# A change to a kernel

A Trainium2 kernel in Tile. Each change is traced through the code before it is run; then its result is given, and at the end why.

## The inputs

From the reference program:

~~~python
D_MODEL = 1024
BATCH = 1
SEQ = 128
DEPTH = 2
DEC_BATCH = 1
DEC_SEQ = 512
PAST_LEN = 128
GRID_W = 64
HEAD_DIM = 64
N_HEADS_NA = 8
N_HEADS_RWKV = 8
N_HEADS_DIFF = 8
D_NA = N_HEADS_NA * HEAD_DIM
D_RWKV = N_HEADS_RWKV * HEAD_DIM
D_DIFF = N_HEADS_DIFF * 2 * HEAD_DIM
NA_KH = 8
NA_KW = 16
DECAY_LORA = 64
ICL_LORA = 64
GATE_LORA = 128
P_RWKV = 3 * D_RWKV + DECAY_LORA + ICL_LORA + GATE_LORA
P_EVEN = 3 * D_NA + P_RWKV
RWKV_SPLITS = (D_RWKV, 2 * D_RWKV, 3 * D_RWKV, 3 * D_RWKV + DECAY_LORA, 3 * D_RWKV + DECAY_LORA + ICL_LORA)
D_FF = -(-(8 * D_MODEL) // (3 * 256)) * 256
N_EVEN = (DEPTH + 1) // 2
N_ODD = DEPTH // 2
Q_BLOCK = 128
ROPE_F = HEAD_DIM // 4
ROPE_BASE = 10000.0
NORM_EPS = 1e-6
GN_EPS = 64e-5
kernel_name = "hybrid_diffusion_na_rwkv7_diffattn_step"
~~~

The reference program's inputs, by name, type and shape:

~~~text
x_prompt: float32 [1, 128, 1024]
x_sample: float32 [1, 512, 1024]
c: float32 [1, 1024]
cache_na_k: float32 [1, 1, 128, 8, 64]
cache_na_v: float32 [1, 1, 128, 8, 64]
state_rwkv: float32 [1, 1, 2, 8, 64, 64]
cache_diff_k: float32 [1, 1, 128, 8, 128]
cache_diff_v: float32 [1, 1, 128, 8, 128]
c_ctx: float32 [1024]
w_ada: float32 [2, 1024, 6144]
b_ada: float32 [2, 6144]
norm_mix: float32 [2, 1024]
norm_ffn: float32 [2, 1024]
norm_final: float32 [1024]
w_in_even: float32 [1, 1024, 3328]
w_out_even: float32 [1, 1024, 1024]
na_rpb: float32 [1, 8, 15, 31]
rw_mu: float32 [1, 2, 1792]
rw_w0: float32 [1, 2, 512]
rw_w2: float32 [1, 2, 64, 512]
rw_a0: float32 [1, 2, 512]
rw_a2: float32 [1, 2, 64, 512]
rw_kk: float32 [1, 512]
rw_ka: float32 [1, 512]
rw_bonus: float32 [1, 2, 8, 64]
rw_g2: float32 [1, 128, 512]
rw_lnw: float32 [1, 512]
rw_lnb: float32 [1, 512]
w_qkv_diff: float32 [1, 1024, 3072]
w_out_diff: float32 [1, 1024, 1024]
diff_lam_q: float32 [1, 2, 64]
diff_lam_k: float32 [1, 2, 64]
diff_subln: float32 [1, 128]
ffn_w1: float32 [2, 1024, 2816]
ffn_w3: float32 [2, 1024, 2816]
ffn_w2: float32 [2, 2816, 1024]
~~~

## The kernel

This version passes the check below. Parts that the changes do not touch are left out, as marked.

~~~python
import math
from contextlib import ExitStack
import numpy as np
import concourse.bass as bass
import concourse.tile as tile
from concourse import mybir
from concourse._compat import with_exitstack
F32 = mybir.dt.float32
F32R = mybir.dt.float32r
I32 = mybir.dt.int32
AF = mybir.ActivationFunctionType
ALU = mybir.AluOpType
AX = mybir.AxisListType
PSUM = bass.MemoryType.PSUM
P = 128
D = 1024
KT = D // P
TS = 512
TP = 128
T = TS + TP
HT = T // 2
GW = 64
NFF = 22
HFF = NFF // 2
NCH = T // 64
LAST = 4
NTN = 8
NTD = 8
NWS = 3
LB = 1
LC = 1
WMAX = KT * P
NEG = -1.0e30
NORM_EPS = 1e-6
GN_EPS = 64e-5
LAM_INIT = 0.8 - 0.6 * math.exp(-0.3 * 1)
CDEC = math.exp(-0.5)
RPW = 64
NA_TILES = ((0, 2), (0, 3), (1, 3), (2, 2))
NA_KIND = (0, 1, 1, 2)
NA_COFF = (16, 0, 0, 0)
NA_MW = (256, 384, 256)
NA_MO = (0, 256, 640)
SMALL = {}
_o = 0
for _n, _w in (("norm", 40), ("bada", 96), ("mu", 28), ("w0", 8), ("a0", 8), ("kk", 4), ("ka", 4),
               ("lnw", 4), ("lnb", 4), ("bon", 8), ("c", 16), ("sub", 1)):
    SMALL[_n] = (_o, _w)
    _o += _w
NSMALL = _o
CONST = {}
# ... lines 52 to 56 left out
NCONST = _o
NKEEP = CONST["ind8"][0]
def bc(ap, pos, n):
    l = [list(x) for x in ap.ap]
    l.insert(pos, [0, n])
    return bass.AP(ap.tensor, ap.offset, l)
@with_exitstack
def tile_backbone(ctx: ExitStack, tc: tile.TileContext, I, O, stop=99):
    nc = tc.nc
    V, A, G, PE, SY = nc.vector, nc.scalar, nc.gpsimd, nc.tensor, nc.sync
    const = ctx.enter_context(tc.tile_pool(name="const", bufs=1))
    SM = ctx.enter_context(tc.tile_pool(name="SM", bufs=4))
    uid = [0]
    def nm(s):
        uid[0] += 1
        return f"{s}{uid[0]}"
    cur = {"lo": V}
    def unit(shape, dt=F32, name="u"):
        return cur["u"].tile(shape, dt, tag="u", name=nm(name))
    def tmp(shape, dt=F32, name="t", pool=None):
        return (pool or cur["t"]).tile(shape, dt, tag="t", name=nm(name))
    def dbg(name, ap):
        if name in O:
            SY.dma_start(O[name], ap)
    small = const.tile([P, NSMALL], F32, name="small")
    SY.dma_start(small, I["small"])
    cst = const.tile([P, NKEEP], F32, name="cst")
    SY.dma_start(cst, I["const"][:, 0:NKEEP])
    def sv(n):
        o, w = SMALL[n]
        return small[:, o:o + w]
    def cv(n):
        o, w = CONST[n]
        return cst[:, o:o + w] if o < NKEEP else cur["cst"][:, o - NKEEP:o - NKEEP + w]
    ident, e0, gm = cv("ident"), cv("e0"), cv("gm")
    ones32 = const.tile([P, 32], F32, name="ones32")
    G.memset(ones32, 1.0)
    ada = [const.tile([P, 48, 2], F32, name="ada0"), const.tile([P, 48, 2], F32, name="ada1")]
    gsc = const.tile([P, 4, KT, 2], F32, name="gsc")
    def ps1(pool, name="ps"):
        return pool.tile([P, 512], F32, tag="ps", name=nm(name))
    def ps2(pool, name="pp"):
        return pool.tile([P, 2, 512], F32, tag="pp", name=nm(name))
    def pair(pool, name="pr"):
        return [ps1(pool, name), ps1(pool, name)]
    def hv(ap, h):
        return ap[:, HT * h:HT * h + HT]
    cs = const.tile([P, KT, 32], F32, name="cs")
    G.memset(cs, 0.0)
    A.activation(cs[:, :, 0:2], sv("c").rearrange("p (k s) -> p k s", s=2), AF.Silu)
    def ada_chunk(l, n, pool, tp=None):
        pa = ps1(pool, "pa")
        wts = []
        for k in range(KT):
            w = tmp([P, 512], name="wa", pool=tp)
            SY.dma_start(w, I["w_ada"][l, n, :, k, :])
            wts.append(w)
        for hi in range(2):
            for g in range(4):
                k = g + 4 * hi
                PE.matmul(pa[32 * g:32 * g + 32, :], lhsT=cs[:, k, :], rhs=wts[k],
                          start=hi == 0, stop=hi == 1, skip_group_check=True)
        sb = tmp([P, 512], name="adas", pool=tp)
        A.copy(sb, pa)
        pt = ps1(pool, "pt")
        for j in range(4):
            PE.transpose(pt[:, 128 * j:128 * j + 128], sb[:, 128 * j:128 * j + 128], ident)
        V.tensor_reduce(out=ada[l][:, 4 * n:4 * n + 4, :],
                        in_=pt.rearrange("p (j g m) -> p j m g", j=4, g=4)[:, :, 0:2, :], axis=AX.X, op=ALU.add)
        b = sv("bada")[:, 48 * l + 4 * n:48 * l + 4 * n + 4]
        V.tensor_tensor(ada[l][:, 4 * n:4 * n + 4, :], ada[l][:, 4 * n:4 * n + 4, :], bc(b, 2, 2), ALU.add)
    def ada_gain(l, which):
        i = 2 * l + which
        g = sv("norm")[:, 8 * i:8 * i + 8]
        V.scalar_tensor_tensor(out=gsc[:, i], in0=ada[l][:, 24 * which + 8:24 * which + 16, :], scalar=1.0,
                               in1=bc(g, 2, 2), op0=ALU.add, op1=ALU.mult)
    def rsqrt4(pss, eps, scale, floor=None, np_=P, ng=4, pool=None):
        pool = pool or SM
        m = pool.tile([P, 160], F32, tag="rm", name=nm("rm"), bufs=1)[0:np_]
        if floor is not None:
            V.tensor_scalar_max(m, pss, floor)
        else:
            V.tensor_scalar(m, pss, scale, eps, op0=ALU.mult, op1=ALU.add)
        s = pool.tile([P, 160], F32, tag="rs", name=nm("rs"), bufs=1)[0:np_]
        V.tensor_scalar(s.bitcast(I32), m.bitcast(I32), -0.5, float(0x5F3759DF), op0=ALU.mult, op1=ALU.add)
        t = pool.tile([P, 160], F32, tag="rt", name=nm("rt"), bufs=1)[0:np_]
        for _ in range(3):
            V.tensor_tensor(t, s, s, ALU.mult)
            V.scalar_tensor_tensor(out=t, in0=t, scalar=-0.5, in1=m, op0=ALU.mult, op1=ALU.mult)
            V.scalar_tensor_tensor(out=s, in0=t, scalar=1.5, in1=s, op0=ALU.add, op1=ALU.mult)
        r4 = (tmp([P, T], name="r4").rearrange("p (a b) -> p a b", a=4) if pool is not SM else
              SM.tile([P, 4, 160], F32, tag="r4", name=nm("r4"), bufs=1))[0:np_, 0:ng]
        V.tensor_tensor(r4, bc(s, 1, ng), bc(gm[0:np_, 0:ng], 2, 160), ALU.mult)
        return r4.rearrange("p a b -> p (a b)")
    def norm_apply(xs, pr, i, shift):
        hh, hl = [], []
        for u in range(KT // 2):
            a = unit([P, 2, T], F32R, "hh")
            b = unit([P, 2, T], F32R, "hl")
            for j in range(2):
# ... lines 157 to 161 left out
                for s, (c0, c1) in enumerate(((0, TS), (TS, T))):
                    A.activation(hf[:, c0:c1], t[:, c0:c1], AF.Identity, scale=gsc[:, i, k, s:s + 1],
                                 bias=shift[:, k, s:s + 1])
                A.copy(a[:, j], hf)
                V.tensor_sub(b[:, j], hf, a[:, j])
                hh.append(a[:, j])
                hl.append(b[:, j])
        return hh, hl
    AHEAD = [0]
    fill = [None]
    class later:
        def __enter__(self):
            if fill[0] is not None:
                self.at = tc.cur_priority
                tc.cur_priority = fill[0]
        def __exit__(self, *a):
            if fill[0] is not None:
                fill[0] = tc.cur_priority
                tc.cur_priority = self.at
    def load_w(src, kn, cols):
        at = tc.cur_priority
        tc.cur_priority = max(0, at - AHEAD[0])
        raw = cur["wr"].tile([P, kn * cols], F32, tag="wr", name=nm("wr"))
        n = kn * cols
        SY.dma_start(raw[:, 0:n], src)
        wh = cur["ws"].tile([P, kn * cols], F32R, tag="wh", name=nm("wh"))
        wl = cur["ws"].tile([P, kn * cols], F32R, tag="wl", name=nm("wl"))
        A.copy(wh[:, 0:n], raw[:, 0:n])
        cur["lo"].tensor_tensor(wl[:, 0:n], raw[:, 0:n], wh[:, 0:n], ALU.subtract)
        tc.cur_priority = at
        return (wh[:, 0:n].rearrange("p (k c) -> p k c", k=kn), wl[:, 0:n].rearrange("p (k c) -> p k c", k=kn))
    def psum(tag):
        if tag in "at":
            return [cur["p"].tile([P, 512], F32, tag=tag, name=nm("ps")) for _ in range(2)]
        pr = cur["p"].tile([P, 2, 512], F32, tag=tag, name=nm("pp"))
        return [pr[:, 0], pr[:, 1]]
    def one(tag="t"):
        return cur["p"].tile([P, 512], F32, tag=tag, name=nm("ps"))
    rot = [0]
    def turn():
        rot[0] += 1
        return "sast"[rot[0] % 4]
    def proj(ws, hh, hl, pp, halves=(0, 1)):
        kn = len(hh)
        wk = [(wh[:, j, :], wl[:, j, :]) for wh, wl in ws for j in range(wh.shape[1])]
        for h in halves:
            for k, (wh, wl) in enumerate(wk):
                for wi, (wt, ht) in enumerate(((wh, hh[k]), (wh, hl[k]), (wl, hh[k]))):
                    with later():
                        PE.matmul(pp[h][:, 0:HT], lhsT=wt, rhs=ht[:, HT * h:HT * h + HT],
                                  start=k == 0 and wi == 0, stop=k == kn - 1 and wi == 2)
        return pp
    def resid(xk, pp, gate, m, halves=(0, 1), nx=None):
        for h in halves:
            for s, (c0, c1) in enumerate(((0, TS), (TS, T))):
                a, b = max(c0, HT * h), min(c1, HT * h + HT)
                if a < b:
                    V.scalar_tensor_tensor(out=xk[:, a:b], in0=pp[h][:, a - HT * h:b - HT * h], scalar=gate[:, m, s:s + 1],
                                           in1=xk[:, a:b], op0=ALU.mult, op1=ALU.add)
            if nx is not None:
                nx.add(m, h)
    def split(src):
        hs, ls = [], []
        for i, t in enumerate(src):
            if i % 2 == 0:
                a = unit([P, 2, T], F32R, "sh")
                b = unit([P, 2, T], F32R, "sl")
            A.copy(a[:, i % 2], t)
            V.tensor_sub(b[:, i % 2], t, a[:, i % 2])
            hs.append(a[:, i % 2])
            ls.append(b[:, i % 2])
        return hs, ls
    class Norm:
        def __init__(self, xs):
            self.xs, self.acc, self.n = xs, {}, {0: 0, 1: 0}
        def add(self, k, h):
            x = self.xs[k][:, HT * h:HT * h + HT]
            if self.n[h] == 0:
                self.acc[h] = cur["ac"].tile([P, HT], F32, tag="acc", name=nm("acc"))
                A.activation(self.acc[h], x, AF.Square)
            else:
                sq = tmp([P, T], name="sq")[:, 0:HT]
                A.activation(sq, x, AF.Square)
                V.tensor_tensor(self.acc[h], self.acc[h], sq, ALU.add)
            self.n[h] += 1
        def rms(self, h):
            assert self.n[h] == KT
            acc = self.acc[h]
            pss = one()
            for j in range(2):
                PE.matmul(pss[32 * j:32 * j + 32, 0:160], lhsT=ones32, rhs=acc[:, 160 * j:160 * j + 160],
                          start=True, stop=True, skip_group_check=True)
            r2 = rsqrt4(pss[0:64, 0:160], NORM_EPS, 1.0 / D, np_=64, ng=2)
            pr = one()
            PE.matmul(pr[:, 0:HT], lhsT=e0[0:64], rhs=r2, start=True, stop=True)
            return pr[:, 0:HT]
    class HNorm(Norm):
        def __init__(self, xs, i, shift):
            super().__init__(xs)
            self.i, self.shift, self.hh, self.hl = i, shift, [], []
        def done(self, h):
            pr = self.rms(h)
            c = slice(HT * h, HT * h + HT)
            for k in range(KT):
                if h == 0:
                    if k % 2 == 0:
                        a, b = unit([P, 2, T], F32R, "hh"), unit([P, 2, T], F32R, "hl")
                    self.hh.append(a[:, k % 2])
                    self.hl.append(b[:, k % 2])
                t = tmp([P, T], name="xn")[:, 0:HT]
                V.tensor_tensor(t, self.xs[k][:, c], pr, ALU.mult)
                hf = tmp([P, T], name="hf")[:, 0:HT]
                for s, (c0, c1) in enumerate(((0, TS), (TS, T))):
                    b0, b1 = max(c0, HT * h) - HT * h, min(c1, HT * h + HT) - HT * h
                    if b0 < b1:
                        A.activation(hf[:, b0:b1], t[:, b0:b1], AF.Identity, scale=gsc[:, self.i, k, s:s + 1],
                                     bias=self.shift[:, k, s:s + 1])
                A.copy(self.hh[k][:, c], hf)
                V.tensor_sub(self.hl[k][:, c], hf, self.hh[k][:, c])
    def load_x(pool=None):
        xs = []
        for u in range(KT // 2):
            x = unit([P, 2, T], name="x") if pool is None else pool.tile([P, 2, T], F32, tag="x", name=nm("x"))
            SY.dma_start(x, I["xT"][:, 2 * u:2 * u + 2, :])
            xs += [x[:, 0], x[:, 1]]
        return xs
    def sumsq(xs):
        acc = tmp([P, T], name="acc")
        for k in range(KT):
            if k == 0:
                A.activation(acc, xs[k], AF.Square)
            else:
                sq = tmp([P, T], name="sq")
                A.activation(sq, xs[k], AF.Square)
                V.tensor_tensor(acc, acc, sq, ALU.add)
        return acc
    def norm_bcast(acc, pp):
        pss = ps2(pp, "pss")
        for j in range(4):
            PE.matmul(pss[32 * j:32 * j + 32, 0, 0:160], lhsT=ones32, rhs=acc[:, 160 * j:160 * j + 160],
                      start=True, stop=True, skip_group_check=True)
        r4 = rsqrt4(pss[:, 0, 0:160], NORM_EPS, 1.0 / D)
        pr = ps2(pp, "pr")
        for h in range(2):
            PE.matmul(pr[:, h, 0:HT], lhsT=e0, rhs=r4[:, HT * h:HT * h + HT], start=True, stop=True)
        return pr
    def ffn(l, hh, hl, xs, nx):
        gate = ada[l][:, 40:48, :]
        with tc.tile_pool(name=f"xf{l}", bufs=6, reuse_waits="tile") as X:
            for half in range(2):
                gh, gl = [], []
                for f in range(HFF):
                    ft = half * HFF + f
                    p1 = proj([load_w(I["w1"][l, ft], KT, 128)], hh, hl, psum("s"))
                    p3 = proj([load_w(I["w3"][l, ft], KT, 128)], hh, hl, psum("at"[f % 2]))
                    s1 = tmp([P, T], name="s1")
                    if f % 2 == 0:
                        ga = X.tile([P, 2, T], F32R, tag="g", name=nm("gh"))
                        gb = unit([P, 2, T], F32R, "gl")
                    for h in range(2):
                        A.activation(hv(s1, h), p1[h][:, 0:HT], AF.Silu)
                        V.tensor_tensor(hv(s1, h), hv(s1, h), p3[h][:, 0:HT], ALU.mult)
                    A.copy(ga[:, f % 2], s1)
                    V.tensor_sub(gb[:, f % 2], s1, ga[:, f % 2])
                    gh.append(ga[:, f % 2])
                    gl.append(gb[:, f % 2])
                def down(m, halves):
                    w2 = I["w2"][l, half, m]
                    pm = proj([load_w(w2[:, 0:6 * P], 6, 128), load_w(w2[:, 6 * P:], HFF - 6, 128)], gh, gl, psum(turn()),
                              halves)
                    resid(xs[m], pm, gate, m, halves, nx if half == 1 else None)
                if half == 0:
                    for m in range(KT):
                        down(m, (0, 1))
            for m in range(KT - LAST):
                down(m, (0, 1))
            for h in range(2):
                for m in range(KT - LAST, KT):
                    down(m, (h,))
                nx.done(h)
    du = tc.dram_tile([4, 4, P, T], F32, name="du")
    dn = tc.dram_tile([3, 4, P, T], F32, name="dn")
    do = tc.dram_tile([8, P, T], F32, name="do")
    def rpool(st, name, bufs, **kw):
        return st.enter_context(tc.tile_pool(name=name, bufs=bufs, side="right", reuse_waits="tile", **kw))
    def lpool(st, name, bufs, **kw):
        return st.enter_context(tc.tile_pool(name=name, bufs=bufs, reuse_waits="tile", **kw))
    def prio(n):
        tc.cur_priority = n
    with tc.tile_pool(name="c0", bufs=1) as c0:
        rst = ExitStack()
        UA = rpool(rst, "UA", 8)
        cur["u"] = UA
        with ExitStack() as st:
# ... lines 356 to 359 left out
            WA = lpool(st, "WAi", 18)
# ... lines 361 to 368 left out
        cur["cst"] = c0.tile([P, NCONST - NKEEP], F32, name="cst2")
# ... lines 370 to 372 left out
        muc = c0.tile([P, 14], F32, name="muc")
        V.tensor_tensor(muc, mu[:, 0], mu[:, 1], ALU.add)
        V.tensor_scalar(muc, muc, -1.0, 1.0, op0=ALU.mult, op1=ALU.add)
        w0h = c0.tile([P, 8], F32, name="w0h")
        V.tensor_scalar_mul(w0h, sv("w0"), 0.5)
        a0h = c0.tile([P, 8], F32, name="a0h")
        V.tensor_scalar_mul(a0h, sv("a0"), 0.5)
        kac = c0.tile([P, 4], F32, name="kac")
        V.tensor_scalar(kac, sv("ka"), -1.0, 1.0, op0=ALU.mult, op1=ALU.add)
        w2a2 = c0.tile([P, 2, 512], F32, name="w2a2")
        SY.dma_start(w2a2, I["w2a2"])
        g2 = c0.tile([P, 512], F32, name="g2")
        SY.dma_start(g2, I["g2"])
        zt = c0.tile([P, T], F32, name="zt")
        G.memset(zt, 1.0)
        G.memset(zt.rearrange("p (c t) -> p c t", t=64)[:, :, 0], 0.0)
        lora = c0.tile([P, T], F32, name="lora")
        glo = c0.tile([P, T], F32, name="glo")
        lst = ExitStack()
        R = lpool(lst, "rw", 1)
        TE = lpool(lst, "TE", 4)
        TM = lpool(lst, "TM", 2)
        TG = lpool(lst, "TG", 3)
# ... lines 396 to 401 left out
        RS = rpool(rst, "RSa", 1)
        def halves(src):
            return [load_w(src[:, 512 * i:512 * i + 512], 4, 128) for i in range(2)]
        def half_proj(ws, h):
            ps = ps1(pp, "pj")
            k = 0
            for wh, wl in ws:
                for j in range(wh.shape[1]):
                    for wi, (wt, ht) in enumerate(((wh, hh[k]), (wh, hl[k]), (wl, hh[k]))):
                        with later():
                            PE.matmul(ps[:, 0:HT], lhsT=wt[:, j, :], rhs=ht[:, HT * h:HT * h + HT],
                                      start=k == 0 and wi == 0, stop=k == KT - 1 and wi == 2)
                    k += 1
            return ps
# ... lines 416 to 453 left out
        def rv_proj(i, t0, p):
            rv = tmp([P, T], name="rv")
            yield from rw_proj(t0 + p, rv)
            G.dma_start(du[i, p], rv)
        def g_proj():
            yield from rw_proj(13, glo)
            A.activation(glo, glo, AF.Tanh, scale=0.5)
            V.tensor_scalar(glo, glo, 0.5, 0.5, op0=ALU.mult, op1=ALU.add)
        def qk_proj(which, p):
            t = tmp([P, T], name="qk")
            ws = halves(I["w_in_qk"][4 * which + p])
            for h in range(2):
                A.copy(hv(t, h), half_proj(ws, h)[:, 0:HT])
                if h == 0:
                    yield 3.2
            G.dma_start(dn[which, p], t)
            if which >= 1:
                G.dma_start(O["na_kT" if which == 1 else "na_vT"][p], t[:, TS:T])
            yield 3.2
        def proj_units():
            seq = [(g_proj,), (kkrv_proj, 1), (kkrv_proj, 2), (kkrv_proj, 3)]
            seq += [(qk_proj, w, p) for p in range(4) for w in range(3)]
            for f_, *args in seq:
                yield from f_(*args)
        def run(gen):
            for _ in gen:
                pass
# ... lines 481 to 492 left out
        def c64(ap):
            return ap.rearrange("p (c t) -> p c t", t=64)
        def role(tag, shape, bufs):
            return R.tile(shape, F32, tag=tag, name=nm(tag), bufs=bufs)
        alt = [None]
        def role2(p, tag, shape, bufs):
            return R.tile(shape, F32, tag=tag, name=nm(tag), bufs=bufs)
        def cps(tag, bufs):
            return qc.tile([P, 512], F32, tag=tag, name=nm(tag), bufs=bufs)
        def rev(ap):
            l = [list(x) for x in ap.ap]
            st_, n = l[-1]
            l[-1] = [-st_, n]
            return bass.AP(ap.tensor, ap.offset + st_ * (n - 1), l)
        BXB = 3
        mk = cv("mk")
        HS = [slice(0, 64), slice(64, 128)]
        OWN = HS
        OTH = [HS[1], HS[0]]
        St = [[c0.tile([P, 2, P], F32, name=nm("S")) for _ in range(2)] for _ in range(2)]
# ... lines 513 to 515 left out
        def chunk(d, i):
            return i if d == 0 else (i + 2) % NCH
# ... lines 518 to 619 left out
        def mid(p, x):
            Am, scr2 = x["Am"], x["scr2"]
            SY.dma_start(St[0][0], I["s0"][:, p].rearrange("d k v -> k d v"))
            MT = role("MT", [P, 2, NCH, 64], 1)
            UV = {}
# ... lines 625 to 641 left out
            AXV = role("BX", [P, NCH, P], BXB)
# ... lines 643 to 657 left out
            MF = tmp([P, 2 * NCH, 32], name="MF", pool=TM)
            MTv = MT.rearrange("p h c t -> p (h c) t")
            FR = [slice(0, 32), slice(64, 96)]
            GR = [slice(32, 64), slice(96, 128)]
# ... lines 662 to 746 left out
            def gps():
                return [cps("c", 2), cps("c", 2)]
# ... lines 749 to 785 left out
        def open_b():
            rst.close()
            N = rpool(rst, "na", 1)
            TN = rpool(rst, "TN", NTN)
            TD = rpool(rst, "TD", NTD)
            qn = rpool(rst, "qn", 2, space=PSUM)
            qa = rpool(rst, "qa", 1, space=PSUM)
            return N, TN, TD, qn, qa
        def dense_b(N, TN, TD, qn, qa):
            nam = N.tile([P, 896], F32, name="nam")
            SY.dma_start(nam, I["na_mask"])
            z128 = N.tile([P, P], F32, name="z128")
            G.memset(z128, 0.0)
            def softmax_rows(sps, bm, n):
                s = tmp([P, 512], name="s", pool=TN)
                mx = SM.tile([P, 2], F32, tag="mx", name=nm("mx"), bufs=8)
                V.tensor_tensor_reduce(out=s[:, 0:n], in0=sps, in1=bm, scale=-0.125, scalar=1.0e38, op0=ALU.add,
                                       op1=ALU.min, accum_out=mx[:, 0:1])
                sm = SM.tile([P, 2], F32, tag="sm", name=nm("sm"), bufs=8)
                A.activation(s[:, 0:n], s[:, 0:n], AF.Exp, scale=-1.0, bias=mx[:, 0:1], accum_out=sm[:, 0:1])
                V.reciprocal(sm[:, 1:2], sm[:, 0:1])
                V.tensor_scalar_mul(s[:, 0:n], s[:, 0:n], sm[:, 1:2])
                return s, n
            def turn_rows(s, n):
                pt = ps1(qn, "pt")
                for i in range(n // 128):
                    PE.transpose(pt[:, 128 * i:128 * i + 128], s[:, 128 * i:128 * i + 128], ident)
                st = tmp([P, 512], name="st", pool=TN)
                A.copy(st[:, 0:n], pt[:, 0:n])
                return st
            def na_pair(p):
                q, k, vf = [N.tile([P, T], F32, tag=f"nqk{i}", name=nm("nqk"), bufs=2) for i in range(3)]
                for i, x in enumerate((q, k, vf)):
                    SY.dma_start(x, dn[i, p])
                vv = N.tile([P, 6, P], F32, tag="nv", name=nm("nv"), bufs=2)
# ... lines 821 to 827 left out
                ck = N.tile([P, P], F32, tag="nck", name=nm("nck"), bufs=2)
# ... lines 829 to 831 left out
                for hh_ in range(2):
                    h = 2 * p + hh_
                    bt = N.tile([P, 8, 48], F32, tag="bt", name=nm("bt"))
# ... lines 835 to 837 left out
                    for kd in range(3):
                        nk = NA_MW[kd]
                        bm = N.tile([P, 128 + nk], F32, tag=f"bm{kd}{hh_}", name=nm("bm"), bufs=1)
# ... lines 841 to 847 left out
                def stage_a(b):
                    out = []
                    if b < 4:
                        t0, nt = NA_TILES[b]
                        nk = 128 * nt
                    for hh_ in range(2):
                        hs = slice(64 * hh_, 64 * hh_ + 64)
                        sp = ps1(qn, "sna")
                        qs = q[hs, 128 * b:128 * b + 128]
                        if b < 4:
                            PE.matmul(sp[:, 0:128], lhsT=qs, rhs=ck[hs, :], start=True, stop=True)
                            PE.matmul(sp[:, 128:128 + nk], lhsT=qs, rhs=k[hs, 128 * t0:128 * t0 + nk], start=True, stop=True)
                            out.append(softmax_rows(sp[:, 0:128 + nk], bms[hh_][NA_KIND[b]], 128 + nk))
                        else:
                            PE.matmul(sp[:, 0:128], lhsT=qs, rhs=k[hs, TS:T], start=True, stop=True)
                            out.append(softmax_rows(sp[:, 0:128], z128, 128))
                    return out
                def stage_b(b, ss):
                    sts = [turn_rows(*x) for x in ss]
                    if b < 4:
                        t0, nt = NA_TILES[b]
                    vi = [0] + [1 + t0 + i for i in range(nt)] if b < 4 else [5]
                    po = ps1(qn, "po")
                    for i, v_ in enumerate(vi):
                        for hh_ in range(2):
                            hs = slice(64 * hh_, 64 * hh_ + 64)
                            PE.matmul(po[hs, 0:128], lhsT=vv[:, v_, hs], rhs=sts[hh_][:, 128 * i:128 * i + 128],
                                      start=i == 0, stop=i == len(vi) - 1, skip_group_check=True)
                    A.copy(ot[:, 128 * b:128 * b + 128], po[:, 0:128])
                def end():
                    SY.dma_start(do[p], ot)
                return stage_a, stage_b, end
            todo = [(0, n) for n in range(4, 12)] + [(1, n) for n in range(12)]
            prev = None
            for p in range(4):
                sa, sb, end = na_pair(p)
                for b in range(5):
                    x = sa(b)
                    if prev is not None:
                        prev[0](*prev[1:3])
                        if prev[3]:
                            prev[3]()
                    prev = (sb, b, x, end if b == 4 else None)
                    ada_chunk(*todo[5 * p + b], qa, tp=TD)
            prev[0](*prev[1:3])
            prev[3]()
        def base(p):
            return 1000000 + 100000 * p
        prio(100000)
        cur["lo"] = G
        fill[0] = 5000000
        run(proj_units())
        low, fill[0] = fill[0], None
# ... lines 901 to 924 left out
        if stop <= 3:
            return
        ada_gain(0, 1)
        ada_gain(1, 0)
        ada_gain(1, 1)
        prio(3000000)
    cur["t"] = ctx.enter_context(tc.tile_pool(name="TT", bufs=5))
    cur["wr"] = ctx.enter_context(tc.tile_pool(name="WR", bufs=2))
    cur["ws"] = ctx.enter_context(tc.tile_pool(name="WS", bufs=3))
    XP = ctx.enter_context(tc.tile_pool(name="XP", bufs=4))
    cur["u"] = ctx.enter_context(tc.tile_pool(name="U", bufs=14))
    cur["ac"] = ctx.enter_context(tc.tile_pool(name="AC", bufs=2))
    PP = ctx.enter_context(tc.tile_pool(name="PP", bufs=1, space=PSUM))
    class Bufs:
        def tile(self, shape, dt, tag, name):
            return PP.tile(shape, dt, tag=tag, name=name, bufs=2)
    cur["p"] = Bufs()
    def w_out(src, xs, gate, oh, ol):
        def go(q, halves, m, nx=None):
            pm = proj([load_w(src[m][:, 512 * q:512 * q + 512], 4, 128)], oh[4 * q:4 * q + 4], ol[4 * q:4 * q + 4],
                      psum(turn()), halves)
            resid(xs[m], pm, gate, m, halves, nx)
        return go
    AHEAD[0] = 600
    xs = load_x(XP)
    oh, ol = [], []
    for p in range(8):
        t = tmp([P, T], name="o")
        SY.dma_start(t, do[p])
        if p % 2 == 0:
            a, b = unit([P, 2, T], F32R, "sh"), unit([P, 2, T], F32R, "sl")
        A.copy(a[:, p % 2], t)
        V.tensor_sub(b[:, p % 2], t, a[:, p % 2])
        oh.append(a[:, p % 2])
        ol.append(b[:, p % 2])
    wo = w_out(I["w_out0"], xs, ada[0][:, 16:24, :], oh, ol)
    for m in range(KT):
        wo(0, (0, 1), m)
    nx = HNorm(xs, 1, ada[0][:, 24:32, :])
    for h in range(2):
        for m in range(KT):
            wo(1, (h,), m, nx)
        nx.done(h)
    hh, hl = nx.hh, nx.hl
    del oh, ol, a, b, wo
    dbg("d_x1", xs[3])
    if stop <= 4:
        return
    nx = HNorm(xs, 2, ada[1][:, 0:8, :])
    ffn(0, hh, hl, xs, nx)
    hh, hl = nx.hh, nx.hl
    dbg("d_x2", xs[3])
    if stop <= 5:
        return
    prio(4000000)
    with tc.tile_pool(name="c1", bufs=1, reuse_waits="tile") as c1, tc.tile_pool(name="VT", bufs=2, reuse_waits="tile") as VT, \
            tc.tile_pool(name="m1", bufs=2, reuse_waits="tile") as m1, \
            tc.tile_pool(name="TA", bufs=5, reuse_waits="tile") as TA:
        subs = c1.tile([P, 1], F32, name="subs")
        V.tensor_scalar_mul(subs, sv("sub"), 1.0 - LAM_INIT)
        nlam = c1.tile([P, 1], F32, name="nlam")
        rope = c1.tile([P, 2, TS], F32, name="rope")
# ... lines 987 to 991 left out
        ls = c1.tile([P, 2], F32, name="ls")
        V.tensor_reduce(out=ls, in_=lt, axis=AX.X, op=ALU.add)
# ... lines 994 to 997 left out
        def v_pair(p, tags):
            src = I["w_v1"][:, 2048 * p:2048 * p + 2048]
            ws = [load_w(src[:, 1024 * i:1024 * i + 1024], 4, 256) for i in range(2)]
            vt = VT.tile([P, 5, 256], F32, tag="v", name=nm("vt"))
            pp = None
            for i in range(5):
                if i % 2 == 0:
                    pp = one(tags)
                acc = pp[:, 256 * (i % 2):256 * (i % 2) + 256]
                for k in range(KT):
                    wh, wl = ws[k // 4]
                    for wi, (wt, ht) in enumerate(((wh, hh[k]), (wh, hl[k]), (wl, hh[k]))):
                        with later():
                            PE.matmul(acc, lhsT=ht[:, 128 * i:128 * i + 128], rhs=wt[:, k % 4, :],
                                      start=k == 0 and wi == 0, stop=k == KT - 1 and wi == 2, skip_group_check=True)
                A.copy(vt[:, i], acc)
            SY.dma_start(O["df_v"][:, 256 * p:256 * p + 256], vt[:, 4])
            return vt
        def qk_head(h, tags):
            res = []
            for which in range(2):
                pj = proj([load_w(I["w_qk1"][8 * which + h], KT, 128)], hh, hl, psum(tags[which]))
                t = tmp([P, T], name="qk")
                for hf in range(2):
                    A.activation(hv(t, hf), pj[hf][:, 0:HT], AF.Copy, scale=0.125 if which == 0 else 1.0)
                if which == 1:
                    SY.dma_start(O["df_kT"][h], t[:, TS:T])
                sw = tmp([P, TS], name="sw")
                V.stream_shuffle(out=sw, in_=t[:, 0:TS], mask=swp)
                G.tensor_tensor(sw, sw, rope[:, 1], ALU.mult)
                V.tensor_tensor(t[:, 0:TS], t[:, 0:TS], rope[:, 0], ALU.mult)
                V.tensor_tensor(t[:, 0:TS], t[:, 0:TS], sw, ALU.add)
                if which == 0:
                    qs = [m1.tile([P, T], F32R, tag=f"q{s}", name=nm("q")) for s in range(2)]
                    for s in range(2):
                        a, b = slice(64 * s, 64 * s + 64), slice(64 - 64 * s, 128 - 64 * s)
                        A.copy(qs[s][a], t[a])
                        V.tensor_sub(qs[s][b], t[a], qs[s][a])
                    res.append(qs)
                else:
                    ks = [m1.tile([P, P + T], F32R, tag=f"k{s}", name=nm("k")) for s in range(3)]
                    ck = tmp([P, P], name="ck", pool=TA)
                    SY.dma_start(ck, I["df_ckT"][h])
                    for src, c0 in ((ck, 0), (t, P)):
                        n = src.shape[-1]
                        cs_ = slice(c0, c0 + n)
                        for s in range(2):
                            a, b = slice(64 * s, 64 * s + 64), slice(64 - 64 * s, 128 - 64 * s)
                            A.copy(ks[s][a, cs_], src[a])
                            A.copy(ks[s][b, cs_], src[a])
                            V.tensor_sub(ks[2][a, cs_], src[a], ks[s][a, cs_])
                    res.append(ks)
            cvh = m1.tile([P, P], F32, tag="cvh", name=nm("cvh"))
            SY.dma_start(cvh, I["df_cv"][:, 128 * h:128 * h + 128])
            return res + [cvh]
        def attend(h, oa, ob, q, k, cvh, vt):
            od = tmp([P, T], name="od")
            fv = slice(128 * (h % 2), 128 * (h % 2) + 128)
            def stage_a(qt):
                sample = qt < 4
                n = T if sample else P
                es, sms = [], []
                for s in range(2):
                    a = slice(64 * s, 64 * s + 64)
                    qc = slice(128 * qt, 128 * qt + 128)
                    sp = cur["p"].tile([P, 2, 512], F32, tag="s", name=nm("sd"))
                    parts = ((0, 0, HT), (1, HT, HT)) if sample else ((0, P + TS, P),)
                    for bk, k0, w_ in parts:
                        PE.matmul(sp[:, bk, 0:w_], lhsT=q[s][:, qc], rhs=k[s][:, k0:k0 + w_], start=True, stop=False)
                    for bk, k0, w_ in parts:
                        PE.matmul(sp[:, bk, 0:w_], lhsT=q[s][a, qc], rhs=k[2][a, k0:k0 + w_], start=False, stop=True)
                    e = tmp([P, T], name="e", pool=TA)
                    mx = SM.tile([P, 1], F32, tag="mx", name=nm("mx"), bufs=8)
                    sm = SM.tile([P, 1], F32, tag="sm", name=nm("sm"), bufs=8)
                    if sample:
                        src = sp[:, :, 0:HT]
                        ev = e.rearrange("p (h n) -> p h n", h=2)
                    else:
                        src = sp[:, 0, 0:P]
                        ev = e[:, 0:P]
                    V.tensor_reduce(out=mx, in_=src, axis=AX.XY if sample else AX.X, op=ALU.max, negate=True)
                    A.activation(ev, src, AF.Exp, bias=mx, accum_out=sm)
                    es.append(e)
                    sms.append(sm)
                rs = TA.tile([P, 2], F32, tag="rs2", name=nm("rs"), bufs=8)
                V.reciprocal(rs[:, 0:1], sms[0])
                V.reciprocal(rs[:, 1:2], sms[1])
                V.tensor_scalar(rs[:, 1:2], rs[:, 1:2], nlam, sms[0], op0=ALU.mult, op1=ALU.mult)
                dg = TA.tile([P, P], F32, tag="dg", name=nm("dg"), bufs=3)
                G.tensor_scalar_mul(dg, ident, rs[:, 0:1])
                e = es[0]
                V.scalar_tensor_tensor(out=e[:, 0:n], in0=es[1][:, 0:n], scalar=rs[:, 1:2], in1=e[:, 0:n],
                                       op0=ALU.mult, op1=ALU.add)
                return e, dg, n
            def stage_b(qt, e, dg, n):
                at = tmp([P, T], name="at", pool=TA)
                for b0 in range(0, n // P, 4):
                    nb = min(4, n // P - b0)
                    pt = one()
                    for i in range(nb):
                        PE.matmul(pt[:, P * i:P * i + P], lhsT=e[:, P * (b0 + i):P * (b0 + i) + P], rhs=dg,
                                  start=True, stop=True)
                    A.copy(at[:, P * b0:P * (b0 + nb)], pt[:, 0:P * nb])
                return at
            def stage_c(qt, at):
                vsrc = ([cvh] + [vt[:, i, fv] for i in range(4)]) if qt < 4 else [vt[:, 4, fv]]
                po = one()
                for i, v_ in enumerate(vsrc):
                    PE.matmul(po[:, 0:P], lhsT=v_, rhs=at[:, P * i:P * i + P], start=i == 0, stop=i == len(vsrc) - 1)
                A.copy(od[:, P * qt:P * qt + P], po[:, 0:P])
# ... lines 1108 to 1113 left out
                    sb[i - LB] = stage_b(order[i - LB], *sa.pop(i - LB))
                if 0 <= i - LC < 5:
                    stage_c(order[i - LC], sb.pop(i - LC))
            sq = tmp([P, T], name="osq")
            A.activation(sq, od, AF.Square)
            pn = one()
            for j in range(4):
                PE.matmul(pn[32 * j:32 * j + 32, 0:160], lhsT=ones32, rhs=sq[:, 160 * j:160 * j + 160],
                          start=True, stop=True, skip_group_check=True)
            r4 = rsqrt4(pn[:, 0:160], NORM_EPS, 1.0 / 128.0)
            for hf in range(2):
                pr = one()
                PE.matmul(pr[:, 0:HT], lhsT=e0, rhs=hv(r4, hf), start=True, stop=True)
                V.scalar_tensor_tensor(out=hv(od, hf), in0=hv(od, hf), scalar=subs[:, 0:1], in1=pr[:, 0:HT],
                                       op0=ALU.mult, op1=ALU.mult)
                A.copy(hv(oa, hf), hv(od, hf))
                V.tensor_sub(hv(ob, hf), hv(od, hf), hv(oa, hf))
            if h == 1:
                dbg("d_od", od)
        oh, ol = [], []
        wo = w_out(I["w_out1"], xs, ada[1][:, 16:24, :], oh, ol)
        AHEAD[0] = 0
        nxt = [qk_head(0, "as"), v_pair(0, "t")]
        low = 8000000
        for h in range(8):
            qk = nxt[0]
# ... lines 1140 to 1153 left out
            if h % 2 == 0:
                a, b = unit([P, 2, T], F32R, "oh"), unit([P, 2, T], F32R, "ol")
            oh.append(a[:, h % 2])
            ol.append(b[:, h % 2])
            attend(h, oh[h], ol[h], *qk, vt)
        del hh, hl, vt, qk, nxt
        prio(low)
        AHEAD[0] = 600
        nx = HNorm(xs, 3, ada[1][:, 24:32, :])
        for h in range(2):
            for m in range(KT):
                wo(1, (h,), m, nx)
            nx.done(h)
        hh, hl = nx.hh, nx.hl
        del oh, ol, a, b
    dbg("d_x3", xs[3])
    if stop <= 6:
        return
    class Last(Norm):
        def done(self, h):
            pr = self.rms(h)
            c = slice(HT * h, HT * h + HT)
            for k in range(KT):
                y = tmp([P, T], name="y")[:, 0:HT]
                V.scalar_tensor_tensor(out=y, in0=xs[k][:, c], scalar=sv("norm")[:, 32 + k:33 + k], in1=pr,
                                       op0=ALU.mult, op1=ALU.mult)
                SY.dma_start(O["yT"][k][:, c], y)
    ffn(1, hh, hl, xs, Last(xs))
    dbg("d_x4", xs[3])
def _cm(a):
    return a.reshape(8, GW, -1).transpose(1, 0, 2).reshape(TS, -1)
def _uncm(a):
    return a.reshape(GW, 8, -1).transpose(1, 0, 2).reshape(TS, -1)
def _wpack(w, cols):
    k, n = w.shape
    return np.ascontiguousarray(w.reshape(k // P, P, n // cols, cols).transpose(2, 1, 0, 3).reshape(n // cols, P, -1))
def _vpack(w, g):
    k, n = w.shape
    w = w.reshape(KT, P, n).transpose(1, 0, 2)
    return np.concatenate([w[:, :, c:c + g].reshape(P, -1) for c in range(0, n, g)], -1)
def _vec(v):
    v = v.reshape(-1, v.shape[-1])
    return v.reshape(v.shape[0], -1, P).transpose(2, 0, 1).reshape(P, -1)
def _consts():
# ... lines 1198 to 1237 left out
    eye = np.tile(np.eye(32, dtype=f).reshape(1, -1), (P, 1))
# ... lines 1239 to 1245 left out
    def put(n, a):
        b, w = SMALL[n]
        sm[:, b:b + w] = a
# ... lines 1249 to 1291 left out
OUTS = {"yT": (KT, P, T), "na_kT": (4, P, P), "na_vT": (4, P, P), "st": (2, 8, 64, 64), "df_kT": (8, P, P), "df_v": (P, 1024)}
def unpack(r):
    y = r["yT"].reshape(D, T).T
    yp = y[TS:][None]
    ys = _uncm(y[:TS])[None]
    nk = r["na_kT"].reshape(8, 64, P).transpose(2, 0, 1)[None, None]
    nv = r["na_vT"].reshape(8, 64, P).transpose(2, 0, 1)[None, None]
    st = r["st"].transpose(0, 1, 3, 2)[None, None]
    dk = r["df_kT"].transpose(2, 0, 1)[None, None]
    dv = r["df_v"].reshape(1, 1, P, 8, P)
    return tuple(np.ascontiguousarray(a) for a in (yp, ys, nk, nv, st, dk, dv))
def kernel(**inputs):
# ... lines 1304 to 1307 left out
    arrays, I, O = {}, {}, {}
    for n, a in arrs.items():
        arrays[f"in_{n}"] = a
        I[n] = nc.dram_tensor(f"in_{n}", a.shape, mybir.dt.from_np(a.dtype), kind="ExternalInput").ap()
    for n, s in OUTS.items():
        O[n] = nc.dram_tensor(f"out_{n}", s, F32, kind="ExternalOutput").ap()
# ... lines 1314 to 1318 left out
~~~

## The check

Each version is built for the chip and then run in the instruction-level simulator with its race detector on. The run must end, and the outputs must be finite and agree with the reference within bounds. A version can fail by a data race, a semaphore race, a deadlock, NaN or inf, wrong values, a read of memory that it has not written, or a refusal by the build. The simulator fills memory that was never written with NaN and refuses most reads of bytes that still belong to an earlier tile. Tile gives a tile its slot at its first write; tiles of one tag take their slots in the order in which the code first writes them, while other ready work may be reordered; a deadlock over slots is found when the kernel is built.

## Change 1, to the kernel above

~~~diff
--- before.py
+++ after.py
@@ -23,10 +23,11 @@
 NFF = 22
 HFF = NFF // 2
 NCH = T // 64
-LAST = 4
+LAST = 3
 NTN = 8
 NTD = 8
 NWS = 3
+NADA = 12
 LB = 1
 LC = 1
 WMAX = KT * P
@@ -41,6 +42,7 @@
 NA_COFF = (16, 0, 0, 0)
 NA_MW = (256, 384, 256)
 NA_MO = (0, 256, 640)
+ADA = [(0, n) for n in range(4, 12)] + [(1, n) for n in range(12)]
 SMALL = {}
 _o = 0
 for _n, _w in (("norm", 40), ("bada", 96), ("mu", 28), ("w0", 8), ("a0", 8), ("kk", 4), ("ka", 4),
@@ -105,12 +107,12 @@
     G.memset(cs, 0.0)
     A.activation(cs[:, :, 0:2], sv("c").rearrange("p (k s) -> p k s", s=2), AF.Silu)
     def ada_chunk(l, n, pool, tp=None):
-        pa = ps1(pool, "pa")
         wts = []
         for k in range(KT):
             w = tmp([P, 512], name="wa", pool=tp)
             SY.dma_start(w, I["w_ada"][l, n, :, k, :])
             wts.append(w)
+        pa, pt = (ps1(pool, "pa"), ps1(pool, "pt")) if pool is not None else psum("s")
         for hi in range(2):
             for g in range(4):
                 k = g + 4 * hi
@@ -118,7 +120,6 @@
                           start=hi == 0, stop=hi == 1, skip_group_check=True)
         sb = tmp([P, 512], name="adas", pool=tp)
         A.copy(sb, pa)
-        pt = ps1(pool, "pt")
         for j in range(4):
             PE.transpose(pt[:, 128 * j:128 * j + 128], sb[:, 128 * j:128 * j + 128], ident)
         V.tensor_reduce(out=ada[l][:, 4 * n:4 * n + 4, :],
@@ -168,6 +169,7 @@
                 hl.append(b[:, j])
         return hh, hl
     AHEAD = [0]
+    lo_turn = [0]
     fill = [None]
     class later:
         def __enter__(self):
@@ -187,7 +189,9 @@
         wh = cur["ws"].tile([P, kn * cols], F32R, tag="wh", name=nm("wh"))
         wl = cur["ws"].tile([P, kn * cols], F32R, tag="wl", name=nm("wl"))
         A.copy(wh[:, 0:n], raw[:, 0:n])
-        cur["lo"].tensor_tensor(wl[:, 0:n], raw[:, 0:n], wh[:, 0:n], ALU.subtract)
+        eng = (V, G)[lo_turn[0] % 2] if cur.get("alt") else cur["lo"]
+        lo_turn[0] += 1
+        eng.tensor_tensor(wl[:, 0:n], raw[:, 0:n], wh[:, 0:n], ALU.subtract)
         tc.cur_priority = at
         return (wh[:, 0:n].rearrange("p (k c) -> p k c", k=kn), wl[:, 0:n].rearrange("p (k c) -> p k c", k=kn))
     def psum(tag):
@@ -240,9 +244,9 @@
                 self.acc[h] = cur["ac"].tile([P, HT], F32, tag="acc", name=nm("acc"))
                 A.activation(self.acc[h], x, AF.Square)
             else:
-                sq = tmp([P, T], name="sq")[:, 0:HT]
+                sq = tmp([P, HT], name="sq")
                 A.activation(sq, x, AF.Square)
-                V.tensor_tensor(self.acc[h], self.acc[h], sq, ALU.add)
+                (G if cur["alt"] else V).tensor_tensor(self.acc[h], self.acc[h], sq, ALU.add)
             self.n[h] += 1
         def rms(self, h):
             assert self.n[h] == KT
@@ -268,16 +272,19 @@
                         a, b = unit([P, 2, T], F32R, "hh"), unit([P, 2, T], F32R, "hl")
                     self.hh.append(a[:, k % 2])
                     self.hl.append(b[:, k % 2])
-                t = tmp([P, T], name="xn")[:, 0:HT]
+                th = tmp([P, 2, HT], name="xn")
+                t, hf = th[:, 0], th[:, 1]
                 V.tensor_tensor(t, self.xs[k][:, c], pr, ALU.mult)
-                hf = tmp([P, T], name="hf")[:, 0:HT]
                 for s, (c0, c1) in enumerate(((0, TS), (TS, T))):
                     b0, b1 = max(c0, HT * h) - HT * h, min(c1, HT * h + HT) - HT * h
                     if b0 < b1:
                         A.activation(hf[:, b0:b1], t[:, b0:b1], AF.Identity, scale=gsc[:, self.i, k, s:s + 1],
                                      bias=self.shift[:, k, s:s + 1])
-                A.copy(self.hh[k][:, c], hf)
-                V.tensor_sub(self.hl[k][:, c], hf, self.hh[k][:, c])
+                if k % 2:
+                    V.tensor_copy(self.hh[k][:, c], hf)
+                else:
+                    A.copy(self.hh[k][:, c], hf)
+                (G if k % 2 else V).tensor_tensor(self.hl[k][:, c], hf, self.hh[k][:, c], ALU.subtract)
     def load_x(pool=None):
         xs = []
         for u in range(KT // 2):
@@ -305,13 +312,15 @@
         for h in range(2):
             PE.matmul(pr[:, h, 0:HT], lhsT=e0, rhs=r4[:, HT * h:HT * h + HT], start=True, stop=True)
         return pr
-    def ffn(l, hh, hl, xs, nx):
+    def ffn(l, hh, hl, xs, nx, extra=None):
         gate = ada[l][:, 40:48, :]
         with tc.tile_pool(name=f"xf{l}", bufs=6, reuse_waits="tile") as X:
             for half in range(2):
                 gh, gl = [], []
                 for f in range(HFF):
                     ft = half * HFF + f
+                    if extra is not None:
+                        extra(ft)
                     p1 = proj([load_w(I["w1"][l, ft], KT, 128)], hh, hl, psum("s"))
                     p3 = proj([load_w(I["w3"][l, ft], KT, 128)], hh, hl, psum("at"[f % 2]))
                     s1 = tmp([P, T], name="s1")
@@ -335,10 +344,12 @@
                         down(m, (0, 1))
             for m in range(KT - LAST):
                 down(m, (0, 1))
+            cur["alt"] = True
             for h in range(2):
                 for m in range(KT - LAST, KT):
                     down(m, (h,))
                 nx.done(h)
+            cur["alt"] = False
     du = tc.dram_tile([4, 4, P, T], F32, name="du")
     dn = tc.dram_tile([3, 4, P, T], F32, name="dn")
     do = tc.dram_tile([8, P, T], F32, name="do")
@@ -877,7 +888,6 @@
                 def end():
                     SY.dma_start(do[p], ot)
                 return stage_a, stage_b, end
-            todo = [(0, n) for n in range(4, 12)] + [(1, n) for n in range(12)]
             prev = None
             for p in range(4):
                 sa, sb, end = na_pair(p)
@@ -888,7 +898,8 @@
                         if prev[3]:
                             prev[3]()
                     prev = (sb, b, x, end if b == 4 else None)
-                    ada_chunk(*todo[5 * p + b], qa, tp=TD)
+                    if 5 * p + b < NADA:
+                        ada_chunk(*ADA[5 * p + b], qa, tp=TD)
             prev[0](*prev[1:3])
             prev[3]()
         def base(p):
@@ -925,26 +936,38 @@
         if stop <= 3:
             return
         ada_gain(0, 1)
-        ada_gain(1, 0)
-        ada_gain(1, 1)
         prio(3000000)
-    cur["t"] = ctx.enter_context(tc.tile_pool(name="TT", bufs=5))
+    cur["t"] = ctx.enter_context(tc.tile_pool(name="TT", bufs=4))
     cur["wr"] = ctx.enter_context(tc.tile_pool(name="WR", bufs=2))
     cur["ws"] = ctx.enter_context(tc.tile_pool(name="WS", bufs=3))
     XP = ctx.enter_context(tc.tile_pool(name="XP", bufs=4))
     cur["u"] = ctx.enter_context(tc.tile_pool(name="U", bufs=14))
     cur["ac"] = ctx.enter_context(tc.tile_pool(name="AC", bufs=2))
+    cur["alt"] = False
     PP = ctx.enter_context(tc.tile_pool(name="PP", bufs=1, space=PSUM))
     class Bufs:
         def tile(self, shape, dt, tag, name):
             return PP.tile(shape, dt, tag=tag, name=name, bufs=2)
     cur["p"] = Bufs()
-    def w_out(src, xs, gate, oh, ol):
-        def go(q, halves, m, nx=None):
-            pm = proj([load_w(src[m][:, 512 * q:512 * q + 512], 4, 128)], oh[4 * q:4 * q + 4], ol[4 * q:4 * q + 4],
-                      psum(turn()), halves)
-            resid(xs[m], pm, gate, m, halves, nx)
-        return go
+    def w_out_tail(src, xs, gate, oh, ol, nx, name):
+        with tc.tile_pool(name=name, bufs=8, reuse_waits="tile") as wp:
+            ws = []
+            for m in range(0, KT, 2):
+                raw = cur["wr"].tile([P, KT * P], F32, tag="wr", name=nm("wr"))
+                SY.dma_start(raw.rearrange("p (m c) -> p m c", m=2), src[m:m + 2, :, 512:1024].rearrange("m p c -> p m c"))
+                wh = wp.tile([P, KT * P], F32R, tag="wb", name=nm("wh"))
+                wl = wp.tile([P, KT * P], F32R, tag="wb", name=nm("wl"))
+                A.copy(wh, raw)
+                (G if m % 4 else V).tensor_tensor(wl, raw, wh, ALU.subtract)
+                for j in range(2):
+                    ws.append([x[:, 512 * j:512 * j + 512].rearrange("p (k c) -> p k c", k=4) for x in (wh, wl)])
+            cur["alt"] = True
+            for h in range(2):
+                for m in range(KT):
+                    pm = proj([ws[m]], oh, ol, psum(turn()), (h,))
+                    resid(xs[m], pm, gate, m, (h,), nx)
+                nx.done(h)
+            cur["alt"] = False
     AHEAD[0] = 600
     xs = load_x(XP)
     oh, ol = [], []
@@ -957,21 +980,27 @@
         V.tensor_sub(b[:, p % 2], t, a[:, p % 2])
         oh.append(a[:, p % 2])
         ol.append(b[:, p % 2])
-    wo = w_out(I["w_out0"], xs, ada[0][:, 16:24, :], oh, ol)
+    gate = ada[0][:, 16:24, :]
     for m in range(KT):
-        wo(0, (0, 1), m)
+        pm = proj([load_w(I["w_out0"][m][:, 0:512], 4, 128)], oh[0:4], ol[0:4], psum(turn()))
+        resid(xs[m], pm, gate, m)
     nx = HNorm(xs, 1, ada[0][:, 24:32, :])
-    for h in range(2):
-        for m in range(KT):
-            wo(1, (h,), m, nx)
-        nx.done(h)
+    w_out_tail(I["w_out0"], xs, gate, oh[4:], ol[4:], nx, "wb0")
     hh, hl = nx.hh, nx.hl
-    del oh, ol, a, b, wo
+    del oh, ol, a, b
     dbg("d_x1", xs[3])
     if stop <= 4:
         return
     nx = HNorm(xs, 2, ada[1][:, 0:8, :])
-    ffn(0, hh, hl, xs, nx)
+    with tc.tile_pool(name="TF", bufs=9, reuse_waits="tile") as TF:
+        def more(f):
+            todo = ADA[NADA:]
+            if f % 2 == 0 and f // 2 < len(todo):
+                ada_chunk(*todo[f // 2], None, tp=TF)
+            if f == NFF - 1:
+                ada_gain(1, 0)
+                ada_gain(1, 1)
+        ffn(0, hh, hl, xs, nx, more)
     hh, hl = nx.hh, nx.hl
     dbg("d_x2", xs[3])
     if stop <= 5:
@@ -1051,7 +1080,7 @@
             SY.dma_start(cvh, I["df_cv"][:, 128 * h:128 * h + 128])
             return res + [cvh]
         def attend(h, oa, ob, q, k, cvh, vt):
-            od = tmp([P, T], name="od")
+            od = TA.tile([P, T], F32, tag="od", name=nm("od"), bufs=2)
             fv = slice(128 * (h % 2), 128 * (h % 2) + 128)
             def stage_a(qt):
                 sample = qt < 4
@@ -1114,12 +1143,13 @@
                     sb[i - LB] = stage_b(order[i - LB], *sa.pop(i - LB))
                 if 0 <= i - LC < 5:
                     stage_c(order[i - LC], sb.pop(i - LC))
-            sq = tmp([P, T], name="osq")
-            A.activation(sq, od, AF.Square)
             pn = one()
-            for j in range(4):
-                PE.matmul(pn[32 * j:32 * j + 32, 0:160], lhsT=ones32, rhs=sq[:, 160 * j:160 * j + 160],
-                          start=True, stop=True, skip_group_check=True)
+            for hf in range(2):
+                sq = TA.tile([P, HT], F32, tag="osq", name=nm("osq"), bufs=1)
+                A.activation(sq, hv(od, hf), AF.Square)
+                for j in range(2):
+                    PE.matmul(pn[64 * hf + 32 * j:64 * hf + 32 * j + 32, 0:160], lhsT=ones32, rhs=sq[:, 160 * j:160 * j + 160],
+                              start=True, stop=True, skip_group_check=True)
             r4 = rsqrt4(pn[:, 0:160], NORM_EPS, 1.0 / 128.0)
             for hf in range(2):
                 pr = one()
@@ -1131,7 +1161,6 @@
             if h == 1:
                 dbg("d_od", od)
         oh, ol = [], []
-        wo = w_out(I["w_out1"], xs, ada[1][:, 16:24, :], oh, ol)
         AHEAD[0] = 0
         nxt = [qk_head(0, "as"), v_pair(0, "t")]
         low = 8000000
@@ -1157,15 +1186,12 @@
             ol.append(b[:, h % 2])
             attend(h, oh[h], ol[h], *qk, vt)
         del hh, hl, vt, qk, nxt
-        prio(low)
-        AHEAD[0] = 600
-        nx = HNorm(xs, 3, ada[1][:, 24:32, :])
-        for h in range(2):
-            for m in range(KT):
-                wo(1, (h,), m, nx)
-            nx.done(h)
-        hh, hl = nx.hh, nx.hl
-        del oh, ol, a, b
+    prio(low)
+    AHEAD[0] = 600
+    nx = HNorm(xs, 3, ada[1][:, 24:32, :])
+    w_out_tail(I["w_out1"], xs, ada[1][:, 16:24, :], oh[4:], ol[4:], nx, "wb1")
+    hh, hl = nx.hh, nx.hl
+    del oh, ol, a, b
     dbg("d_x3", xs[3])
     if stop <= 6:
         return
@@ -1174,7 +1200,7 @@
             pr = self.rms(h)
             c = slice(HT * h, HT * h + HT)
             for k in range(KT):
-                y = tmp([P, T], name="y")[:, 0:HT]
+                y = tmp([P, HT], name="y")
                 V.scalar_tensor_tensor(out=y, in0=xs[k][:, c], scalar=sv("norm")[:, 32 + k:33 + k], in1=pr,
                                        op0=ALU.mult, op1=ALU.mult)
                 SY.dma_start(O["yT"][k][:, c], y)
~~~

### Trace

1. Hunks in order.
- Constants: `LAST` 4→3, new `NADA = 12`, and the `ADA` list of 20 pairs.
- `ada_chunk`: `pa` and `pt` are both taken before the matmuls, from the pool or from `psum("s")`.
- `load_w`: V and G alternate when `cur["alt"]` is set.
- `Norm.add`: `sq` is [P,320] and the sum may run on G.
- `HNorm.done`: one tile `th` holds `t` and `hf`; odd `k` uses V for the copy and G for the subtraction.
- `ffn`: an `extra` callback, and `alt` set around the tail.
- `dense_b`: 12 ada chunks instead of 20. Two `ada_gain` calls move.
- TT goes from 5 to 4 slots.
- `w_out` becomes `w_out_tail`, with a pool of 8 `wb` tiles.
- New pool TF, 9 slots, around the first `ffn`.
- `attend`: `od` and `osq` move to TA; `pn` is built in halves.
- The tail of the second output projection moves after the c1 pools close.
- `Last`: `y` is [P,320].

2. `pa, pt = (ps1(pool, "pa"), ps1(pool, "pt"))` with `qa = rpool(rst, "qa", 1, space=PSUM)`. Can two tiles of one tag and one slot block each other? The slot is taken at first write. `pa` is first written by the matmul and last read by `A.copy(sb, pa)`. `pt` is first written by the transposes, which read `sb`. The slot is therefore free when `pt` needs it, and the write order is pa, pt. No cycle arises.

3. With `pool` None, `psum("s")` gives `pr[:, 0]` and `pr[:, 1]`, two banks of one [P,2,512] tile. The eight matmuls write bank 0 in four quadrants with `start=hi == 0`; each quadrant gets its start, then its accumulation. The transposes go to bank 1 and accumulate nothing. The Trainium skill puts the zero region at one bank times the written quadrants, so the banks do not disturb each other. PP still holds s 2×2, a 2 and t 2, which is 8 banks.

4. TF slots: a chunk writes 8 `wa` tiles and one `adas`, 9 of [P,512]. The next chunk's first `wa` takes the first freed slot. The extra call precedes `p1`, so "s" is written in the order chunk, p1, chunk-free f, p1. Each waits only on earlier code. The chunk matmuls are outside `later()`, and `proj`'s are inside it. In the first region, is the fill priority active? `low, fill[0] = fill[0], None` sets it to None before, so the order there stays plain.

5. Is every ada chunk written before use? ADA[0:12] is (0,4..11) and (1,0..3). `HNorm(xs, 2, ada[1][:, 0:8, :])` needs chunks (1,0),(1,1). `gsc[2]` needs columns 8:16, chunks 2 and 3. All are made in `dense_b`. The first ffn's gate `ada[0][:, 40:48]` is (0,10),(0,11), also there. `more(f)` at f=0,2,…,14 makes (1,4)…(1,11). At f=21 it calls both gains; `ada_gain(1, 1)` reads 32:40, chunks 8 and 9, made at f=8 and 10. `nx.done(0)` is traced after f=21, so `gsc[:, 2]` is written before its read. This closes with `if f == NFF - 1:`, reached because the second half runs ft=11..21.

6. `LAST = 3`: m=0..4 go with both halves, 5..7 per half. `nx.add` runs 5+3=8 times per half, meeting `assert self.n[h] == KT`. `cur["alt"]` is set to False before any Norm exists; `load_w` uses `.get` for the earlier phase.

7. G operands: `acc`, `sq`, `hf`, `hh`, `hl`, `raw`, `wh`, `wl` are SBUF. `pr` in PSUM is read only by V. G wrote F32R low parts already through `cur["lo"] = G`. The odd-k `V.tensor_copy` rounds to F32R and the low part is the remainder of that stored value, so the split sum remains consistent. Both inputs of each V operation start at partition 0, so the two-quadrant hang described by the Trainium skill does not apply.

8. `w_out_tail`: four trips m=0,2,4,6 write 4×2=8 `wb` tiles into 8 slots, so none rotates. The DMA source is [2,P,512] turned to p m c; the destination is p (m c) with c=512. `ws[m]` for m=0 takes columns 0:512 of the first pair, m=7 takes 512:1024 of the last. In `proj`, `kn`=4 with `oh[4:]`, so start is at k=0 and stop at k=3. The `wr` slots are shared with hoisted `load_w` loads, but first writes stay in code order and each raw tile is freed by its copy and subtraction, which need only fresh `wb` slots.

9. U slots: oh/ol take 8 units, hh/hl another 8, against 14. The first two pairs of oh and ol are last read in the q=0 loop, freeing 4 before `nx.done(0)`. Then 4+8=12 fit. The wb1 pool opens after c1, VT, m1 and TA close, and `oh[4:]` lives in U, so those bytes survive.

10. Does q=0 of w_out1 survive the removal of `wo`? The printed old tail ran only `wo(1, …)`, so heads 0–3 are projected in the unchanged lines 1140 to 1153, which are left out. If they named `wo`, the build would stop on an undefined name. They are not visible, and `go` has no way to choose a PSUM tag, so a form with `proj` written out is possible there. This stays an unseen risk.

11. `attend`: the quadrant is 64·hf+32·j, so 0, 32, 64, 96; columns 160·j of half hf equal global 320·hf+160·j, the same mapping as four 160-wide pieces. `osq` with one slot: the half 1 Square waits for the two half 0 matmuls, which depend on no later tile. `od` has two slots and leaves TT, which removes a long holder and suits four TT slots; `qk_head` holds at most t and sw per pass.

12. Space in the first ffn: U 71680, TT 10240, WR 8192, WS 24576, XP 20480, AC 2560, xf 30720, TF 18432 give 186880 bytes, about 26000 under 208 KiB (212992) before SM and constants of roughly 9 KiB. It fits.

13. Space in attention: the base pools are 137728; VT 10240; m1 q 10240, k 18432, cvh 1024; TA 12800+1536+256+5120+1280=20992. That is 198656. SM is about 4992, the constants about 4128 if `cst` keeps ident, e0 and gm, and c1 about 4192 printed. The sum is 211968 against about 212800. The net growth over the passing kernel is 6400−2560=3840. The constant layout and the `lt` storage are in left-out lines, so less than 1 KiB is left for them and the total cannot be closed.

14. The printed logic closes on dependencies, slots, banks and values. The riskiest new access is `pt` in the one-slot `qa` pool, closed by `A.copy(sb, pa)` before the transposes. What remains is the attention space total and the unseen use of `wo`, either of which would be a build refusal. Neither is shown by a printed line, so a pass is the forecast.

Verdict before the run: it passes the check (chance of passing: 68 in 100).

### Result

The version passed the check.

## Why change 1 passed

A near version read memory that it had not written, or went out of bounds:

~~~text
RuntimeError: Attempt to read data for sbuf tensor gsc_69 (id: 11) accessed memory that's uninitialized
~~~

From that version to this one:

~~~diff
--- before.py
+++ after.py
@@ -998,7 +998,8 @@
             if f % 2 == 0 and f // 2 < len(todo):
                 ada_chunk(*todo[f // 2], None, tp=TF)
+            if f == NFF - 1:
+                ada_gain(1, 0)
+                ada_gain(1, 1)
         ffn(0, hh, hl, xs, nx, more)
-        ada_gain(1, 0)
-        ada_gain(1, 1)
     hh, hl = nx.hh, nx.hl
     dbg("d_x2", xs[3])
~~~

The easiest place to break was `gsc[:, 2]`. The change drops `ada_gain(1, 0)` and `ada_gain(1, 1)` from the early phase, so each must be issued again before its first reader. For `gsc[:, 2]` that reader is inside the first `ffn`: `nx.done(h)`, with `nx = HNorm(xs, 2, ...)`, passes `scale=gsc[:, self.i, k, s:s + 1]`.

The line `if f == NFF - 1:` in `more` issues both gains at f = 21. This is after the chunks (1, 4) to (1, 11), made at f = 0, 2, ..., 14, and before `nx.done`, which follows the second half's f loop.

The near version called the gains after `ffn(0, hh, hl, xs, nx, more)`, so `nx.done` read bytes that no earlier instruction had written. Its message names `gsc_69` as uninitialized. It gives no instruction or index; `gsc[:, 2]` is the likely read, since `gsc[:, 3]` is not read until the later `HNorm(xs, 3, ...)`.

The deciding rule is in the code and the message: Tile orders a read only after writes already issued in the program, so a write issued later cannot serve it.

On a chip. No chip run of this version is shown, and a pass in the simulator leaves that open.

The trace in hindsight. The forecast was right. Step 5 decided it: `ada_gain(1, 0)` needs chunks 2 and 3 from `dense_b`, `ada_gain(1, 1)` needs chunks 8 and 9 made at f = 8 and 10, and both precede `nx.done(0)`. Step 14 calls `pt` in the one-slot `qa` pool a new access, which is not so: the passing kernel already wrote `pa` and `pt` to that slot in the same order, and only the tile request moved. The byte sums of steps 12 and 13 recount to 186880 and 211968.

Step 14 ranked `pt` in `qa` as riskiest; the near run failed on the `gsc` order instead. Steps 10 and 13 rested on left-out lines, and step 4 on none of them resetting `fill[0]`. The pass settles that nothing executed there needs the removed `wo` and that the attention pools fit.

To carry over. When a computation is moved into a callback inside a later phase, find the first reader of its result within that phase, here the `nx.done` at the end of `ffn`, and check that the callback's last trip issues the write before it.
